# A change to a kernel

A Trainium2 kernel in raw Bass. Each change is traced through the code before it is run; then its result is given, and at the end why.

## The inputs

From the reference program:

~~~python
D_MODEL = 1024
BATCH = 1
SEQ = 256
DEPTH = 2
EPS = 1e-6
ROPE_THETA = 500000.0
Q_BLOCK = 128
D_FF = 2816
NEG_BIG = -1e30
FORCE_SCORE = 1e9
A_HEADS = 6
A_Q_RANK = 192
A_KV_RANK = 128
A_NOPE = 64
A_ROPE = 32
A_V = 64
B_HEADS = 6
B_KV_GROUPS = 2
B_HPG = B_HEADS // B_KV_GROUPS
B_DH = 64
B_ROT = B_DH // 4
CMP_LEN = 32
CMP_STRIDE = 16
SLC_LEN = 64
SLC_TOPN = 16
WINDOW = 512
C_HEADS = 4
C_DH = 32
C_ROT = C_DH // 4
MIX_WIDTH = A_HEADS * A_V + B_HEADS * B_DH + C_HEADS * 2 * C_DH
A_COLS = A_Q_RANK + A_KV_RANK + A_ROPE
B_COLS = B_HEADS * B_DH + 6 * B_KV_GROUPS * B_DH + 3 * B_HEADS
C_COLS = 3 * C_HEADS * 2 * C_DH
IN_COLS = A_COLS + B_COLS + C_COLS
DEPTH_2 = 1
D_MIX = 2 * D_MODEL
D_SSD = D_MIX // 2
D_SC = D_MIX - D_SSD
SSD_HEADDIM = 64
SSD_HEADS = D_SSD // SSD_HEADDIM
SSD_GROUPS = 4
SSD_HPG = SSD_HEADS // SSD_GROUPS
SSD_STATE = 128
SSD_CONV = 4
D_XBC = D_SSD + 2 * SSD_GROUPS * SSD_STATE
CHUNK = 128
SC_GROUPS = 16
SC_CONV = 3
N_META = 16
TOP_K = 2
def setup_inputs(seed=0):
    out = dict(first_inputs(seed))
    for name, value in second_inputs(seed + 1).items():
        if name != "x":
            out[name + "_2"] = value
    return out
def setup_inputs(seed=0):
    import zlib
    import numpy as np
    out = dict(_drawn_inputs(seed))
    spreads = {}
    factors = {'mla_q_norm': 6.252,
     'mla_kv_norm': 6.299,
     'nsa_pe_k': 5.56,
     'diff_sub_norm': 3.485,
     'ssd_conv_b_2': 2.965,
     'ssd_norm_2': 3.706,
     'sc_norm_2': 3.328,
     'norm_ffn_2': 3.145,
     'router_group_b_2': 4.363,
     'router_expert_b_2': 4.185,
     'norm_final_2': 2.833}
    for name, (base, spread) in spreads.items():
        noise = np.random.default_rng([zlib.crc32(name.encode()), seed]).standard_normal(out[name].shape)
        drawn = base * np.exp(spread * noise) if base else spread * noise
        out[name] = jnp.asarray(drawn.astype(out[name].dtype))
    for name, factor in factors.items():
        out[name] = (out[name] * factor).astype(out[name].dtype)
    return out
~~~

## The kernel

This version passes the check below. Parts that the changes do not touch are left out, as marked.

~~~python
from contextlib import ExitStack
import numpy as np
import concourse.bass as bass
from concourse import mybir
F32 = mybir.dt.float32
F32R = mybir.dt.float32r
BF16 = mybir.dt.bfloat16
I32 = mybir.dt.int32
ALU = mybir.AluOpType
ACT = mybir.ActivationFunctionType
AX = mybir.AxisListType.X
P = 128
D = 1024
KT = D // P
T = 256
META = 16
TT = T + META
# ... lines 18 to 39 left out
DE = 512
# ... lines 41 to 74 left out
    def rotation(rows, heads, width, start, half, shift=0, out=None):
# ... lines 76 to 110 left out
class Marks:
    def __init__(self, sem, names):
        self.sem, self.names, self.next = sem, list(names), 0
    def inc(self, name):
        assert self.names[self.next % len(self.names)] == name, (name, self.names[self.next % len(self.names)])
        self.next += 1
        return 1
    def at(self, name, round_=0):
        return round_ * len(self.names) + (self.names.index(name) + 1)
def build(nc, a, out):
    ctx = ExitStack()
    with ctx:
        def sb(name, shape, dt=F32):
            return ctx.enter_context(nc.sbuf_tensor(name, shape, dt))
        def sem(name):
            return ctx.enter_context(nc.semaphore(name))
# ... lines 127 to 129 left out
        X = sb("X", [P, KT, TT])
        TMP = sb("TMP", [P, KT, TT])
# ... lines 132 to 137 left out
        HH = sb("HH", [P, 2, TT], F32R)
        HL = sb("HL", [P, 2, TT], F32R)
        K = sb("K", [P, K_COLS])
        GC = sb("GC", [P, 96])
        CW = sb("CW", [P, 104])
# ... lines 143 to 153 left out
        YS = sb("YS", [P, 2, 12])
# ... lines 155 to 160 left out
        psum = ctx.enter_context(nc.psum_tensor("psum", [P, 8, 512], F32))
        parts = {"one": arena, "two": arena, "moe": arena}
        def own(part, name, shape, dt=F32):
            size = 4
            for s in shape[1:]:
                size *= s
            if dt == BF16:
                size //= 2
            t = nc.alloc_sbuf_tensor_at(name, shape, dt, offset=parts[part])
            parts[part] += (size + 31) // 32 * 32
            return t
# ... lines 172 to 200 left out
        MX = own("one", "MX", [P, 2, 3])
        SUMS = own("one", "SUMS", [P, HEADS, 2])
# ... lines 203 to 240 left out
        DTX = own("two", "DTX", [P, 8, 48])
# ... lines 242 to 252 left out
        parts["moe"] = XS_AT
        RT = own("moe", "RT", [P, 2, 128])
        PX = own("moe", "PX", [P, 32])
        PLAN = own("moe", "PLAN", [P, 4], I32)
        POS0 = own("moe", "POS0", [P, 2])
        POSQ = own("moe", "POSQ", [P, 2])
        POSB = own("moe", "POSB", [P, T])
        SEL = own("moe", "SEL", [P, 2, P])
# ... lines 261 to 267 stand in the diff
        GAINL = own("moe", "GAINL", [P, D])
        WRG = own("moe", "WRG", [P, KT, 20])
        assert parts["moe"] <= RAW_AT
        parts["moe"] = RAW_AT
        raw_x = raw + [own("moe", f"unit_raw{i}", [P, UNIT]) for i in range(3, 8)]
        assert parts["moe"] <= parts["two"]
        parts["moe"] = arena
        XTK = own("moe", "XTK", [P, 2, D])
        YTH = own("moe", "YTH", [P, D], F32R)
        YTL = own("moe", "YTL", [P, D], F32R)
        assert parts["moe"] <= YH_AT
        parts["moe"] = YH_AT
        high_x = high + [own("moe", "unit_high3", [P, UNIT], F32R)]
        low_x = low + [own("moe", "unit_low3", [P, UNIT], F32R)]
        assert parts["moe"] <= XS_AT
        UTF = TMP[:, :, :].rearrange("p k t -> p (k t)")[:, 0:2 * D].rearrange("p (t d) -> p t d", t=2)
        OTOK = UTF
# ... lines 285 to 314 left out
        gains_in = sem("gain_rows_in")
# ... lines 316 to 320 left out
        def used(g, c):
            return 3 * g + (c + 4)
# ... lines 323 to 327 left out
        def split_high(act, g, c, w=UNIT):
# ... lines 329 to 331 left out
            act.activation(high[s][:, 0:w], raw[s][:, 0:w], ACT.Copy).then_inc(unit_high, 1)
# ... lines 333 to 343 left out
        SEQ = slice(META, TT)
        CASTS = ((id_b, K_ID), (tri_b, K_TRI), (one_b, K_ONE), (maskT_b, K_MASKT))
        def late_norm_pool(pool, i):
# ... lines 347 to 353 left out
            pool.tensor_tensor(TMP[:, 0:2, SEQ], TMP[:, 0:2, SEQ], TMP[:, 4:6, SEQ], ALU.add).then_inc(summed, 1)
# ... lines 355 to 360 left out
        def late_norm_act(act, i, gain, free=None, unit=None):
# ... lines 362 to 370 left out
            for half in range(2):
                k = slice(4 * half, 4 * half + 4)
                act.activation(TMP[:, k, SEQ], X[:, k, SEQ], ACT.Square).then_inc(squares, 1)
        def late_std_act(act, i):
            act.wait_ge(stat, i + 1)
            act.activation(STD[:, SEQ], psum[:, 6, SEQ], ACT.Sqrt, scale=1.0 / D, bias=eps[:, :]).then_inc(std, 1)
# ... lines 377 to 451 left out
        def mlp_act(act, f, i, g, c0, trig=False):
# ... lines 453 to 455 left out
            def high_step(it, dst=HH):
                act.wait_ge(h_ready, f * STEPS + it + 1)
                act.activation(dst[:, :, 0:T], H[:, :, 0:T], ACT.Copy).then_inc(h_high, 1)
# ... lines 459 to 467 left out
            if trig:
# ... lines 469 to 472 left out
                act.activation(COS[:, :, :], COS[:, :, :], ACT.Sin, scale=-1.0, bias=quarter[:, :]).then_inc(tables, 1)
            act.wait_ge(unit_used, used(g, c0 + 4))
            high_step(1)
            with act.Fori(2, STEPS - 1) as it:
# ... lines 477 to 480 left out
                act.wait_ge(unit_used, used(g + it, c0 + 1))
# ... lines 482 to 488 left out
        def mlp_dve(dve, f, i, g, c0, vectors=False):
            def gate(g_, c):
                dve.wait_ge(unit_used, used(g_, c))
                dve.tensor_tensor(SG[:, :, 0:T], two(psum[:, G_BANK, :]), RSTD2, ALU.mult).then_inc(gate_scaled, 1)
            def product(g_, c, it, first=False):
# ... lines 494 to 496 left out
                dve.wait_ge(unit_used, used(g_, c))
# ... lines 498 to 542 left out
        def mlp_residual(dve, f, g, c, i=None, gain=None):
            for j in range(4):
                if j < 3:
                    dve.wait_ge(bank_done, 3 * f + (j + 1))
                else:
                    dve.wait_ge(unit_used, used(g, c))
                dve.scalar_tensor_tensor(out=X[:, 2 * j:2 * j + 2, SEQ], in0=two(psum[:, j, :]), scalar=0.5,
                                         in1=X[:, 2 * j:2 * j + 2, SEQ], op0=ALU.mult, op1=ALU.add).then_inc(x_ready, 1)
# ... lines 551 to 566 left out
        pe_marks = Marks(sem("mixer_pe"), ["stat", "kpe", "rot0", "uq0", "uq1", "uq2", "rot1", "nope", "ra", "mla_v", "s0", "s1", "rot2",
# ... lines 568 to 572 left out
        act_marks = Marks(sem("mixer_act"), ["sq", "std", "lam", "uq0", "uq1", "uq2", "nope", "mla_v", "e0", "e1", "h1e", "pt0", "pt1", "e2",
# ... lines 574 to 577 left out
        dve_marks = Marks(sem("mixer_dve"), ["p0", "p1", "cqn", "lam_in", "p2", "p3", "kpe", "rot0", "rot1", "p4", "ra", "blocks", "p5",
# ... lines 579 to 583 left out
        pool_marks = Marks(sem("mixer_pool"), ["cos0", "cos1", "kpe", "qcos", "stacks_k", "stacks_v", "cos2", "cos3", "cos4"])
# ... lines 585 to 936 left out
        def mixer_act(act, l, g):
            def high_of(n):
                split_high(act, g, C1 + n, UNIT if n < PROJ_UNITS else OUT_WIDTH[n - PROJ_UNITS] if n < PROJ_UNITS + OUT_UNITS else UNIT)
            def weights(h):
                act.wait_ge(DM.sem, DM.at(f"m{h}", l))
                for t, (c0, c1) in enumerate(((0, P), (P, 3 * P))):
                    ins = act.activation(PROB[:, h % 2, c0:c1], PROB[:, h % 2, c0:c1], ACT.Exp, bias=MX[:, h % 2, t:t + 1],
                                         scale=-1.0, accum_out=SUMS[:, h, t:t + 1])
# ... lines 945 to 971 left out
            for n in range(3):
                act.wait_ge(PM.sem, PM.at(f"uq{n}", l))
                act.activation(QA[:, 2 * n:2 * n + 2, :], two(psum[0:96, 4 + n, :]), ACT.Copy).then_inc(AM.sem, AM.inc(f"uq{n}"))
# ... lines 975 to 1003 left out
            act.activation(VB[:, :, 256:512], two(psum[:, 2, :]), ACT.Copy).then_inc(AM.sem, AM.inc("vb_c"))
# ... lines 1005 to 1029 left out
            act.activation(VB[:, :, 0:256], two(psum[:, 3, :]), ACT.Copy).then_inc(AM.sem, AM.inc("vb_b"))
# ... lines 1031 to 1072 left out
        def mixer_dve(dve, l, g, i):
            def low_of(n):
                split_low(dve, g, C1 + n, UNIT if n < PROJ_UNITS else OUT_WIDTH[n - PROJ_UNITS] if n < PROJ_UNITS + OUT_UNITS else UNIT)
            def projected(j):
                dve.wait_ge(unit_used, used(g, C1 + j))
# ... lines 1078 to 1088 left out
            def maxima(h):
# ... lines 1090 to 1092 left out
                for t, (c0, c1, m0) in enumerate(((0, P, K_MASK.start), (P, 3 * P, K_ZERO.start))):
                    ins = dve.tensor_tensor_reduce(out=PROB[:, h % 2, c0:c1], in0=psum[:, b, c0:c1], in1=K[:, m0:K_MASK.stop],
                                                   scale=-head_of(h)[4], scalar=3e38, op0=ALU.add, op1=ALU.min,
                                                   accum_out=MX[:, h % 2, t:t + 1])
# ... lines 1097 to 1142 left out
            def out_low(mark, ready, k0, n, bank):
                dve.wait_ge(AM.sem, AM.at(ready, l))
                dve.tensor_tensor(UL[:, k0:k0 + n, SEQ], psum[:, bank, 0:n * T].rearrange("p (k t) -> p k t", k=n),
                                  UH[:, k0:k0 + n, SEQ].bitcast(F32), ALU.subtract).then_inc(DM.sem, DM.inc(mark))
# ... lines 1147 to 1311 left out
            for j in range(4):
                if j < 3:
                    dve.wait_ge(PM.sem, PM.at(f"x{j}", l))
                else:
                    dve.wait_ge(unit_used, used(g, C3 - 1))
# ... lines 1317 to 1356 left out
        G2 = BLOCK1_UNITS // 3
        ZU, XU, SU, WU, EU = 0, 4, 12, 24, 32
        N6 = 3 * LAYERS
        W_ORDER = (4, 5, 6, 7, 0, 1, 2, 3)
# ... lines 1361 to 1367 stand in the diff
                   + ["gc0", "xs7", "tok0", "decays", "sq0", "gc1", "tok1", "lt10", "lt11", "lt12", "sc_std0", "sq1", "lt13",
                      "sch0", "gc2", "sc_std1", "sq2", "tok2", "ystd1", "sch1", "gc3", "uhy1", "lt20", "lt21", "lt22", "lt23",
                      "sc_std2", "sq3", "sch2", "sc_std3", "ystd2", "sch3", "uhy2"]
                   + ["xt0", "ss", "u_std", "xt1", "g_exp", "t_exp"])
        EM = Marks(sem("hybrid_dve"), ["m_r", "wdt_l", "rs", "u0", "u1", "rs_t", "ul0", "ul1", "rstd0"]
                   + [x for j in range(8) for x in [f"x{j}"] + (["dt_raw", "dt_abs"] if j == 1 else []) + (["dt_r"] if j == 5 else [])]
# ... lines 1374 to 1381 stand in the diff
        STATE_B = ((6, 7), (4, 5))
        CB_B = {1: 7, 2: 6}
        def banks(pair):
# ... lines 1385 to 1414 left out
        def hybrid_pe(pe):
# ... lines 1416 to 1534 left out
            def after_half(h):
# ... lines 1536 to 1539 left out
                elif h == 3:
                    pe.wait_ge(HM.sem, HM.at("dA"))
# ... lines 1542 to 1547 left out
                elif h == 5:
                    pe.wait_ge(EM.sem, EM.at("cums"))
                    pe.wait_ge(HM.sem, HM.at("xdec0"))
# ... lines 1551 to 1565 left out
                elif h == 15:
                    pe.wait_ge(EM.sem, EM.at("yt1"))
                    pe.wait_ge(HM.sem, HM.at("xdec1"))
# ... lines 1569 to 1585 left out
            for i in range(12):
# ... lines 1587 to 1602 left out
                for m in range(2):
                    for k in range(KT):
                        w = slice(k * 256 + m * P, k * 256 + m * P + P)
                        if kind == 2:
                            mm = mm3(pe, psum[:, pair, m * T:(m + 1) * T], high[s][:, w], low[s][:, w], UNH[:, k, SEQ], UNL[:, k, SEQ],
# ... lines 1608 to 1614 left out
            def to_tokens(k):
                pe.wait_ge(residual, k // 2 + 1)
                for n in range(2):
                    mm = pe.transpose(psum[:, 4 + 2 * n + k // 4, (k % 4) * P:(k % 4) * P + P],
# ... lines 1619 to 1625 stand in the diff
                c, r = WU + u, W_ORDER[u]
                s = c % 3
                unit_ready(pe, G2, c)
# ... lines 1629 to 1635 left out
                for d in range(KT):
                    for a_ in range(2):
                        k = 2 * r + a_
                        xh, xl = (UH[:, k, SEQ], UL[:, k, SEQ]) if k < 8 else (YH[:, k - 8, :], YL[:, k - 8, :])
                        w = slice(a_ * D + d * P, a_ * D + d * P + P)
                        mm = mm3(pe, psum[:, d // 2, (d % 2) * T:(d % 2 + 1) * T], high[s][:, w], low[s][:, w], xh, xl,
# ... lines 1642 to 1655 stand in the diff
                for m in (2 * j, 2 * j + 1):
                    ins = act.activation(XS[:, m, :], XS[:, m, :], ACT.Silu, bias=CW[:, 64 + m:65 + m])
                ins.then_inc(BM.sem, BM.inc(f"xs{j}"))
            def silu_z(half):
                act.wait_ge(unit_used, used(G2, 2 * half + 1))
                act.wait_ge(EM.sem, EM.at("rs_t"))
                for n in range(2):
                    ins = act.activation(ZS[:, n, half * 512:half * 512 + 512], psum[:, 2 * half + n, :], ACT.Silu, scale=RSK[:, n:n + 1])
                ins.then_inc(BM.sem, BM.inc(f"z{half}"))
            act.wait_ge(small2_in, SMALLS2 * 16)
            act.activation(YTOK[0:META, :], METAN[0:META, :], ACT.Square, accum_out=MSS[0:META, 0:1])
            act.drain()
            act.activation(MSS[0:META, 1:2], MSS[0:META, 0:1], ACT.Sqrt, scale=1.0 / D, bias=eps[0:META, :]).then_inc(BM.sem, BM.inc("m_std"))
            act.activation(WDTH[:, :, :], WDT[:, :, :], ACT.Copy).then_inc(BM.sem, BM.inc("wdt_h"))
            act.wait_ge(QM.sem, QM.at("stat"))
            act.activation(STD[:, SEQ], psum[:, 6, 0:T], ACT.Sqrt, scale=1.0 / D, bias=eps2[:, :]).then_inc(BM.sem, BM.inc("std"))
            act.wait_ge(EM.sem, EM.at("m_r"))
            act.activation(METAN[0:META, :], METAN[0:META, :], ACT.Copy, scale=MSS[0:META, 2:3]).then_inc(BM.sem, BM.inc("m_n"))
            split_high(act, G2, 2)
            split_high(act, G2, 3)
            for half in range(2):
                act.wait_ge(EM.sem, EM.at(f"u{half}"))
                act.activation(UNH[:, 4 * half:4 * half + 4, :], UN[:, 4 * half:4 * half + 4, :], ACT.Copy).then_inc(BM.sem, BM.inc(f"uh{half}"))
# ... lines 1679 to 1681 left out
            act.activation(SG[:, 0, 0:T], psum[:, 5, 0:T], ACT.Sqrt, scale=1.0 / D, bias=eps[:, :]).then_inc(BM.sem, BM.inc("std0"))
# ... lines 1683 to 1688 left out
            for j in range(8):
                act.wait_ge(unit_used, used(G2, XU + j))
                for m in range(2):
                    ins = act.activation(XS[:, 2 * j + m, :], psum[:, bank_of(j) + m, 0:TT], ACT.Copy,
                                         scale=CW[:, 48 + 2 * j + m:49 + 2 * j + m])
                ins.then_inc(BM.sem, BM.inc(f"x{j}"))
                split_high(act, G2, XU + j + 3)
                if j == 0:
                    act.wait_ge(QM.sem, QM.at("dt_t"))
                    act.activation(DTT[0:16, :], psum[0:16, 7, 0:TT], ACT.Copy).then_inc(BM.sem, BM.inc("dtt"))
                else:
                    silu_xs(j - 1)
                if j == 4:
                    act.wait_ge(EM.sem, EM.at("dt_abs"))
                    act.activation(DTX[:, 3, :], DTX[:, 3, :], ACT.Exp, scale=-1.0).then_inc(BM.sem, BM.inc("dt_exp"))
# ... lines 1704 to 1722 left out
            def y_std(n):
                if n == 1:
                    act.wait_ge(HM.sem, HM.at("yz1"))
                else:
                    act.wait_ge(EM.sem, EM.at("yz2"))
                for gq in range(4):
                    act.activation(XDT[:, gq * 256:gq * 256 + 256], YTOK[:, gq * 256:gq * 256 + 256], ACT.Square,
                                   accum_out=YS[:, n - 1, gq:gq + 1])
# ... lines 1731 to 1746 left out
            def short_square(j):
                act.wait_ge(EM.sem, EM.at(f"sc{j}"))
                act.activation(SQ[:, :, :], YSC[:, 2 * j:2 * j + 2, :], ACT.Square).then_inc(BM.sem, BM.inc(f"sq{j}"))
            def short_high(j):
                act.wait_ge(EM.sem, EM.at(f"scn{j}"))
                act.activation(YH[:, 2 * j:2 * j + 2, :], YSC[:, 2 * j:2 * j + 2, :], ACT.Copy).then_inc(BM.sem, BM.inc(f"sch{j}"))
            for i in range(12):
                j, kind = divmod(i, 3)
                c, pair = SU + i, 2 * (i % 2)
                if kind == 0:
                    act.wait_ge(unit_used, used(G2, c))
                    if j >= 2:
                        act.wait_ge(EM.sem, EM.at(f"scn{j - 2}"))
                    act.activation(SG[:, :, :], psum[:, pair:pair + 2, 0:TT], ACT.Copy).then_inc(BM.sem, BM.inc(f"gc{j}"))
# ... lines 1761 to 1822 left out
        def hybrid_dve(dve):
            dve.memset(DTX[:, :, :], 0.0)
            dve.wait_ge(BM.sem, BM.at("m_std"))
            dve.reciprocal(MSS[0:META, 2:3], MSS[0:META, 1:2]).then_inc(EM.sem, EM.inc("m_r"))
# ... lines 1827 to 1829 left out
            dve.reciprocal(RSTD[:, SEQ], STD[:, SEQ]).then_inc(EM.sem, EM.inc("rs"))
# ... lines 1831 to 1852 left out
            for j in range(8):
# ... lines 1854 to 1874 left out
                if j == 5:
                    dve.wait_ge(HM.sem, HM.at("dt_s"))
                    dve.reciprocal(DTX[:, 4, :], DTX[:, 4, :]).then_inc(EM.sem, EM.inc("dt_r"))
            def scaled_tokens(n):
                w = CHUNKS[n][1]
                dve.wait_ge(BM.sem, BM.at(f"tok{n}"))
                if n == 0:
                    dve.wait_ge(HM.sem, HM.at("dA"))
                elif n == 1:
                    dve.wait_ge(HM.sem, HM.at("xdec0"))
                else:
                    dve.wait_ge(QM.sem, QM.at("y1"))
                    dve.wait_ge(HM.sem, HM.at("xdec1"))
# ... lines 1888 to 1893 left out
            def summed_outputs(n):
# ... lines 1895 to 1897 left out
                dve.wait_ge(HM.sem, HM.at(f"xd{n}"))
# ... lines 1899 to 1933 left out
            for i in range(12):
# ... lines 1935 to 1938 left out
                elif kind == 1:
                    if j == 0:
                        dve.wait_ge(HM.sem, HM.at("res"))
                    dve.wait_ge(BM.sem, BM.at(f"gc{j}"))
                    dve.wait_ge(unit_used, used(G2, c))
# ... lines 1944 to 1956 left out
                else:
                    dve.wait_ge(unit_used, used(G2, c))
                    dve.tensor_tensor(YSC[:, 2 * j:2 * j + 2, :], CV[:, :, SEQ], two(psum[:, pair, :]), ALU.mult).then_inc(EM.sem, EM.inc(f"sc{j}"))
# ... lines 1960 to 1984 left out
                elif i == 7:
                    dve.wait_ge(QM.sem, QM.at("s1"))
                    dve.wait_ge(HM.sem, HM.at("sdec"))
# ... lines 1988 to 2014 left out
            dve.memset(SELT[:, :].bitcast(F32), 0.0)
            dve.memset(RT[:, :, :], 0.0)
# ... lines 2017 to 2022 stand in the diff
                else:
                    dve.wait_ge(unit_used, used(G2, WU + 7))
                dve.tensor_tensor(X[:, 2 * j:2 * j + 2, SEQ], two(psum[:, j, :]), X[:, 2 * j:2 * j + 2, SEQ], ALU.add).then_inc(residual, 1)
        def hybrid_pool(pool):
            pool.wait_ge(squares, 2 * N6 + 1)
            pool.tensor_tensor(FOLD[:, 0:2, :], TMP[:, 0:2, SEQ], TMP[:, 2:4, SEQ], ALU.add)
            pool.wait_ge(squares, 2 * N6 + 2)
            pool.tensor_tensor(FOLD[:, 2:4, :], TMP[:, 4:6, SEQ], TMP[:, 6:8, SEQ], ALU.add)
# ... lines 2031 to 2034 left out
            pool.tensor_tensor(X[:, :, SEQ], X[:, :, SEQ], H[:, 0:1, 0:T].to_broadcast([P, KT, T]), ALU.mult).then_inc(HM.sem, HM.inc("res"))
            _, dt, dA, e, s1, s2, p, neg = (DTX[:, n, :] for n in (0, 1, 2, 3, 4, 5, 6, 7))
            pool.wait_ge(BM.sem, BM.at("a_exp"))
            pool.tensor_scalar(s1, e, 2.0, None, ALU.add).then_inc(HM.sem, HM.inc("dt_s"))
# ... lines 2039 to 2059 left out
            pool.tensor_scalar(dA, neg, -1.0, None, ALU.mult).then_inc(HM.sem, HM.inc("dA"))
            def decayed(n):
# ... lines 2062 to 2067 left out
                pool.tensor_tensor(per_head(XDEC, w), per_head(XDT, w), col(5, n, w), ALU.mult).then_inc(HM.sem, HM.inc(f"xdec{n}"))
            def skipped(n):
                pool.wait_ge(EM.sem, EM.at(f"xdt{n}"))
                pool.tensor_tensor(per_head(XTOK, P), per_head(XTOK, P), ROWS2[:, 2, :].unsqueeze(2).to_broadcast([P, 16, 64]), ALU.mult)\
                    .then_inc(HM.sem, HM.inc(f"xd{n}"))
# ... lines 2073 to 2076 left out
            pool.tensor_tensor(per_head(STATE, P), per_head(STATE, P), col(6, 1, P), ALU.mult).then_inc(HM.sem, HM.inc("sdec"))
            pool.wait_ge(EM.sem, EM.at("yt1"))
            pool.tensor_tensor(YTOK[:, :], YTOK[:, :], ZS[:, 0, :], ALU.mult).then_inc(HM.sem, HM.inc("yz1"))
# ... lines 2080 to 2082 left out
        GROUPS, PER_GROUP = 4, 4
# ... lines 2084 to 2088 left out
        selected = sem("expert_selected")
# ... lines 2090 to 2103 left out
        hh4 = HH[:, :, :].rearrange("p m t -> p (m t)")[:, 0:DE].rearrange("p (m s) -> p m s", m=4)
        hl4 = HL[:, :, :].rearrange("p m t -> p (m t)")[:, 0:DE].rearrange("p (m s) -> p m s", m=4)
# ... lines 2106 to 2123 left out
        def expert_high(act, q, g, e, free=None):
            act.wait_ge(raw_loaded[(e + 3) % RAWS], 48 * q + 16 * (e // RAWS + 1))
            act.wait_ge(unit_used, 3 * g + (EU + e) if free is None else free)
            act.activation(high_x[e % SPLITS][:, :], raw_x[(e + 3) % RAWS][:, :], ACT.Copy).then_inc(unit_high, 1)
        def expert_low(dve, g, e):
            dve.wait_ge(unit_high, 3 * g + (EU + e + 1))
            dve.tensor_tensor(low_x[e % SPLITS][:, :], raw_x[(e + 3) % RAWS][:, :], high_x[e % SPLITS][:, :].bitcast(F32),
                              ALU.subtract).then_inc(unit_low, 1)
# ... lines 2132 to 2142 left out
        def first_loads_sp(sp):
            sp.wait_ge(ssd_over, 1)
            sp.dma_start(GAINF[:, :], a["norm_ffn_2_row"].to_broadcast([P, D])).then_inc(gains_in, 16)
            sp.dma_start(GAINL[:, :], a["norm_final_2"].to_broadcast([P, D])).then_inc(gains_in, 16)
            for unit in list(expert_order())[0:5]:
                expert_load(sp, 0, *unit)
        def expert_sp(sp):
            order = list(expert_order())
            def load_some(q, group, units):
                g = G2 + q * (PASS_UNITS // 3)
                for unit in units:
                    sp.wait_ge(unit_low, 3 * g + (EU + unit_of(*unit) - RAWS + 4))
                    expert_load(sp, group, *unit)
            for e, c in ((5, EU - 2), (6, EU - 1), (7, EU - 1)):
                sp.wait_ge(unit_low, 3 * G2 + c + 4)
                expert_load(sp, 0, *order[e])
            with sp.Fori(0, GROUPS - 1) as q:
                load_some(q, q, order[RAWS:])
                load_some(q + 1, q + 1, order[:RAWS])
            load_some(GROUPS - 1, GROUPS - 1, order[RAWS:])
            sp.wait_ge(EM.sem, EM.at("plan"))
            extra = sp.value_load(PLAN[0:1, 0:1], min_val=0, max_val=1)
            group = sp.value_load(PLAN[0:1, 1:2], min_val=0, max_val=3)
            load_some(GROUPS, group, order[:AHEAD])
            with sp.If(extra > 0):
# ... lines 2168 to 2177 stand in the diff
            pe.matmul(psum[:, 2, 4:8], tri_b[:, :], OH[:, 1, :], start=False, stop=True, skip_group_check=True)
# ... lines 2179 to 2212 stand in the diff
            def c(n, m=None):
                return RT[:, :, n:(n + 1 if m is None else m)]
            def wide(n):
                return c(n).to_broadcast([P, 2, 4])
            tie = K[:, K_TIE].unsqueeze(1).to_broadcast([P, 2, 4])
            def first_max(values, m, eq, m2, onehot):
                dve.tensor_reduce(c(m), values, AX, ALU.max)
# ... lines 2220 to 2224 left out
                dve.tensor_reduce(c(m2), c(eq, eq + 4), AX, ALU.max)
                dve.drain()
                return dve.tensor_tensor(c(onehot, onehot + 4), c(eq, eq + 4), wide(m2), ALU.is_equal)
            dve.wait_ge(gains_in, 32)
# ... lines 2229 to 2246 stand in the diff
            dve.drain()
# ... lines 2248 to 2276 stand in the diff
            dve.tensor_reduce(c(23), c(24, 28), AX, ALU.add)
            four = "p n (g e) -> p n g e"
            dve.tensor_tensor(c(40, 56).rearrange(four, g=4), c(4, 20).rearrange(four, g=4),
# ... lines 2280 to 2282 left out
            dve.tensor_reduce(c(56, 60), c(40, 56).rearrange("p n (g e) -> p n e g", g=4), AX, ALU.add)
            dve.drain()
            dve.tensor_tensor(RT[:, :, 23], RT[:, :, 23], RS[:, 2:4], ALU.mult)
# ... lines 2286 to 2293 left out
            dve.tensor_tensor(c(84), c(62), c(60), ALU.subtract).then_inc(EM.sem, EM.inc("t_sub"))
            expert_low(dve, G2, 2)
# ... lines 2296 to 2304 left out
            dve.drain()
            dve.tensor_tensor(c(92, 96), c(80, 84), wide(86), ALU.mult)
            dve.drain()
# ... lines 2308 to 2313 stand in the diff
                dve.tensor_scalar(SEL[:, n, :], K[:, K_IOTA], POSQ[:, n:n + 1], RS[:, n:n + 1], ALU.is_equal, ALU.mult)
            dve.drain()
            dve.tensor_scalar(POSQ[:, :], POSQ[:, :], float(P), None, ALU.subtract).then_inc(selected, 1)
# ... lines 2317 to 2322 stand in the diff
                        mm = pe.matmul(psum[:, GATHER_B[half], kk * P:kk * P + P], UTF[:, n, k * P:k * P + P], SEL[:, n, :],
                                       start=(kk == 0 and n == 0), stop=(n == 1), skip_group_check=True)
                mm.then_inc(gathered, 1)
        def evacuate_act(act, q):
            for half in range(2):
                act.wait_ge(gathered, 2 * q + (half + 1))
                act.activation(UH[:, 4 * half:4 * half + 4, 0:P], psum[:, GATHER_B[half], :].rearrange("p (k s) -> p k s", k=4),
                               ACT.Copy).then_inc(ug_high, 1)
# ... lines 2331 to 2341 left out
                                       start=(part == 0), stop=(part == 1), skip_group_check=True)
                mm.then_inc(scattered, 1)
        def add_dve(dve, q, n):
# ... lines 2345 to 2350 stand in the diff
                    e = unit_of(j, kind, u)
                    s = e % SPLITS
                    pe.wait_ge(unit_low, 3 * g + (EU + e + 4))
# ... lines 2354 to 2365 left out
            def down(g, j, q):
                pe.wait_ge(h_low, (4 * q + (EB + j)) + 1)
                for u in range(2):
                    e = unit_of(j, 2, u)
                    s = e % SPLITS
                    pe.wait_ge(unit_low, 3 * g + (EU + e + 4))
# ... lines 2372 to 2381 left out
            with pe.Fori(0, passes) as q:
# ... lines 2383 to 2385 left out
                pe.wait_ge(EM.sem, EM.at("comb"))
                for n in range(2):
                    mm = pe.matmul(psum[:, W_B, 0:4], SEL[:, n, :], RT[:, n, 92:96], start=(n == 0), stop=(n == 1))
# ... lines 2389 to 2399 left out
                gather_pe(pe, q + 1)
# ... lines 2401 to 2404 left out
        def expert_act(act):
            def high_step(j, q):
                act.wait_ge(h_trans, 4 * q + (j + 1))
                act.activation(hh4, psum[:, T_B, :].rearrange("p (m s) -> p m s", m=4), ACT.Copy).then_inc(h_high, 1)
            def silu_step(j, q, g):
                if j:
# ... lines 2411 to 2416 stand in the diff
                expert_high(act, q, g, 3)
                silu_step(0, q, g)
                for j in range(1, PER_GROUP):
                    base = unit_of(j, 0, 0)
                    for d in range(4):
                        expert_high(act, q, g, base + d)
                    high_step(j - 1, q)
                    silu_step(j, q, g)
                    for d in range(4, 6):
                        expert_high(act, q, g, base + d)
                for d in range(2):
                    expert_high(act, q, g, unit_of(3, 2, d))
                evacuate_act(act, q + 1)
                high_step(3, q)
                for d in range(AHEAD):
                    expert_high(act, q, g, PASS_UNITS + d)
                act.wait_ge(unit_used, used(g, EU + unit_of(3, 2, 1)))
                act.activation(halves(YTH[:, :]), psum[:, Y_B:Y_B + 2, :], ACT.Copy).then_inc(y_high, 1)
            for n in range(2):
                act.wait_ge(added, 2 * passes + (n + 1))
                act.activation(psum[:, 0:2, :], halves(XTK[:, n, :]), ACT.Square, accum_out=SS[:, n, 0:1])
                act.drain()
                act.activation(RS[:, 2 + n:3 + n], SS[:, n, 0:1], ACT.Sqrt, scale=1.0 / D, bias=eps[:, :]).then_inc(final_sq, 1)
        def expert_dve(dve):
# ... lines 2441 to 2444 left out
            def product(g, j, q):
                dve.wait_ge(silu, (4 * q + (EB + j)) + 1)
                dve.wait_ge(unit_used, used(g, EU + unit_of(j, 1, 1)))
# ... lines 2448 to 2508 left out
        def start_small_sp(sp):
            sp.wait_ge(mixer_free, LAYERS + 1)
            sp.dma_start(METAN[0:META, :], a["meta_tokens_2"]).then_inc(small2_in, 16)
# ... lines 2512 to 2530 left out
        def start_act_program(act):
# ... lines 2532 to 2542 left out
            for j in range(2):
                act.activation(X[:, 2 * j:2 * j + 2, SEQ], two(psum[:, 1 + j, :]), ACT.Copy).then_inc(x_ready, 1)
# ... lines 2545 to 2549 left out
            act.activation(CW[:, :], psum[:, 0, P:P + 104], ACT.Copy).then_inc(start_act, 1)
            act.drain()
        def start_dve_program(dve):
# ... lines 2553 to 2581 left out
            for j in range(2, 4):
                dve.tensor_copy(X[:, 2 * j:2 * j + 2, SEQ], two(psum[:, 1 + j, :])).then_inc(x_ready, 1)
# ... lines 2584 to 2658 left out
        def _(pool):
            pool.wait_ge(consts_in, 32)
            with pool.Fori(0, LAYERS) as l:
                late_norm_pool(pool, 3 * l)
                late_norm_pool(pool, 3 * l + 1)
# ... lines 2664 to 2669 stand in the diff
TILED = ("ffn1_norm", "mix_norm", "ffn2_norm", "norm_mix_2", "norm_ffn_2", "ssd_norm_2",
         "sc_norm_2", "ssd_conv_b_2", "final_norm")
def views(a):
# ... lines 2673 to 2706 left out
~~~

## The check

Each version is built for the chip and then run in the instruction-level simulator with its race detector on. The run must end, and the outputs must be finite and agree with the reference within bounds. A version can fail by a data race, a semaphore race, a deadlock, NaN or inf, wrong values, a read of memory that it has not written, or a refusal by the build. The simulator fills memory that was never written with NaN and refuses most reads of bytes that still belong to an earlier tile.

## Change 1, to the kernel above

~~~diff
--- before.py
+++ after.py
@@ -261,7 +261,6 @@
         SELT = own("moe", "SELT", [P, T], F32R)
         WSLOT = own("moe", "WSLOT", [P, 4])
         OH = own("moe", "OH", [P, 2, 4], BF16)
-        LGT = own("moe", "LGT", [P, T])
         SS = own("moe", "SS", [P, 2, 2])
         RS = own("moe", "RS", [P, 4])
         GAINF = own("moe", "GAINF", [P, D])
@@ -1361,7 +1360,7 @@
         QM = Marks(sem("hybrid_pe"), ["stat", "meta_t", "sum0", "rs_t", "dt_t", "dt", "tok0", "cum", "s0", "tok1", "l10", "l11", "l12",
                                       "sc_stat0", "l13", "y1", "s1", "sc_stat1", "tok2", "f1", "l20", "l21", "l22", "l23", "sc_stat2",
                                       "y2", "sc_stat3", "f2", "out0", "out1", "out2",
-                                      "x_t0", "x_t1", "router", "counts", "position_b"])
+                                      "x_t0", "x_t1", "counts", "position_b"])
         BM = Marks(sem("hybrid_act"), ["m_std", "wdt_h", "std", "m_n", "uh0", "uh1", "z0", "std0", "xg", "z1"]
                    + [x for j in range(8) for x in [f"x{j}"] + (["dtt"] if j == 0 else [f"xs{j - 1}"])
                       + (["dt_exp", "a_exp"] if j == 4 else [])]
@@ -1374,8 +1373,8 @@
                    + ["xdt0", "h0", "cums", "sc0", "state0", "xdt1", "h1", "mt10", "mt11", "mt12", "sc1", "scn0", "sc_low0", "mt13",
                       "yo1", "yt1", "h2", "state1", "sc2", "scn1", "sc_low1", "yn1", "xdt2", "uly1", "h3", "mt20", "mt21", "mt22", "mt23",
                       "sc3", "scn2", "sc_low2", "yo2", "yt2", "yz2", "scn3", "yn2", "sc_low3", "uly2"]
-                   + ["logits_t", "ss_sum", "group", "g_sub", "plan", "position", "t_sub", "comb"])
-        HM = Marks(sem("hybrid_pool"), ["res", "dt_s", "dA", "xdec0", "xdec1", "xd1", "sdec", "yz1", "xd2"])
+                   + ["ss_sum", "group", "g_sub", "position", "plan", "t_sub", "comb"])
+        HM = Marks(sem("hybrid_pool"), ["res", "dt_s", "dA", "xdec0", "xdec1", "xd1", "sdec", "yz1", "xd2", "utf"])
         TOK_B = (4, 5)
         L_B = {1: (4, 5, 6, 4), 2: (7, 4, 5, 7)}
         DIAG_B, OFF_B, FEAT_B = (4, 5), (6, 7), (4, 5)
@@ -1619,7 +1618,9 @@
                                       X[:, k, META + n * P:META + n * P + P], K[:, K_ID])
                 if k == 3:
                     mm.then_inc(QM.sem, QM.inc("x_t0"))
-                mm = pe.matmul(psum[0:20, 0, 0:T], WRG[:, k, :], X[:, k, SEQ], start=(k == 0), stop=(k == KT - 1))
+                for n in range(2):
+                    mm = pe.matmul(psum[:, 0, n * 20:n * 20 + 20], X[:, k, META + n * P:META + n * P + P], WRG[:, k, :],
+                                   start=(k == 0 and n == 0), stop=(k == KT - 1), skip_group_check=True)
                 if k == KT - 1:
                     mm.then_inc(QM.sem, QM.inc("x_t1"))
             for u in range(8):
@@ -1642,14 +1643,17 @@
                                  start=(u == 0 and d % 2 == 0 and a_ == 0), stop=True)
                     if u == 7 and d % 2 and d < KT - 1:
                         mm.then_inc(QM.sem, QM.inc(f"out{d // 2}"))
+                    if u == 7 and d == 5:
+                        for n in range(4):
+                            to_tokens(n)
                 mm.then_inc(unit_used, 1)
                 if u == 0:
                     pe.wait_ge(EM.sem, EM.at("yo2"))
                     short_stat(3, 6)
                 if u == 2:
                     features(2)
-            for k in range(KT):
-                to_tokens(k)
+            for n in range(4, KT):
+                to_tokens(n)
         def hybrid_act(act):
             def silu_xs(j):
                 act.wait_ge(EM.sem, EM.at(f"x{j}"))
@@ -2017,6 +2021,7 @@
             dve.memset(PX[:, :], 0.0)
             dve.tensor_tensor(WRG[:, :, :], WR[:, :, :], GC[:, 64:72].unsqueeze(2).to_broadcast([P, KT, 20]), ALU.mult)
             w_low(dve, 7)
+            expert_low(dve, G2, 0)
             for j in range(4):
                 if j < 3:
                     dve.wait_ge(QM.sem, QM.at(f"out{j}"))
@@ -2168,10 +2173,6 @@
                 load_some(GROUPS, group, order[AHEAD:])
                 load_some(GROUPS + 1, group, order[:AHEAD])
         def router_pe(pe):
-            pe.wait_ge(EM.sem, EM.at("logits_t"))
-            for n in range(2):
-                mm = pe.transpose(psum[:, 1, n * 20:n * 20 + 20], LGT[0:20, n * P:n * P + P], K[0:20, 0:20])
-            mm.then_inc(QM.sem, QM.inc("router"))
             pe.wait_ge(EM.sem, EM.at("group"))
             pe.matmul(psum[:, 2, 0:4], tri_b[:, :], OH[:, 0, :], start=True, stop=True, skip_group_check=True)
             pe.matmul(psum[:, 2, 4:8], one_b[:, :], OH[:, 0, :], start=False, stop=False, skip_group_check=True)
@@ -2179,34 +2180,32 @@
             pe.matmul(psum[:, 2, 8:12], one_b[:, :], OH[:, 0, :], start=False, stop=False, skip_group_check=True)
             pe.matmul(psum[:, 2, 8:12], one_b[:, :], OH[:, 1, :], start=False, stop=True, skip_group_check=True)\
               .then_inc(QM.sem, QM.inc("counts"))
-            pe.wait_ge(BM.sem, BM.at("xt1"))
-            gather_pe(pe, 0)
+            pe.wait_ge(EM.sem, EM.at("position"))
             for n in range(2):
                 mm = pe.matmul(psum[:, 3, n * P:n * P + P], POS0[:, n:n + 1].to_broadcast([P, P]), K[:, K_ID],
                                start=(n == 0), stop=True, skip_group_check=True)
             mm.then_inc(QM.sem, QM.inc("position_b"))
+            pe.wait_ge(BM.sem, BM.at("xt1"))
+            gather_pe(pe, 0)
         def router_act(act):
+            expert_high(act, 0, G2, 0, used(G2, EU - 2))
             act.wait_ge(QM.sem, QM.at("x_t0"))
             for n in range(2):
                 ins = act.activation(XTK[:, n, 0:512], psum[:, 4 + 2 * n, :], ACT.Copy)
             ins.then_inc(BM.sem, BM.inc("xt0"))
             for n in range(2):
                 act.activation((sg_flat, h_flat)[n], psum[:, 4 + 2 * n, :], ACT.Square, accum_out=SS[:, n, 0:1])
-            expert_high(act, 0, G2, 0, used(G2, EU - 2))
+            expert_high(act, 0, G2, 1, used(G2, EU - 1))
             act.wait_ge(QM.sem, QM.at("x_t1"))
-            for n in range(2):
-                ins = act.activation((hh4, hl4)[n].rearrange("p m s -> p (m s)"), psum[:, 5 + 2 * n, :], ACT.Square, accum_out=SS[:, n, 1:2])
-            ins.then_inc(BM.sem, BM.inc("ss"))
+            act.activation(hh4.rearrange("p m s -> p (m s)"), psum[:, 5, :], ACT.Square, accum_out=SS[:, 0, 1:2])\
+               .then_inc(BM.sem, BM.inc("ss"))
             act.wait_ge(EM.sem, EM.at("ss_sum"))
             act.activation(RS[:, 2:4], RS[:, 0:2], ACT.Sqrt, scale=1.0 / D, bias=eps[:, :]).then_inc(BM.sem, BM.inc("u_std"))
-            for n in range(2):
-                ins = act.activation(XTK[:, n, 512:D], psum[:, 5 + 2 * n, :], ACT.Copy)
-            ins.then_inc(BM.sem, BM.inc("xt1"))
-            expert_high(act, 0, G2, 1, used(G2, EU - 1))
+            act.activation(XTK[:, 0, 512:D], psum[:, 5, :], ACT.Copy).then_inc(BM.sem, BM.inc("xt1"))
             act.wait_ge(EM.sem, EM.at("g_sub"))
             act.activation(RT[:, :, 24:28], RT[:, :, 24:28], ACT.Exp).then_inc(BM.sem, BM.inc("g_exp"))
+            expert_high(act, 0, G2, 2)
             evacuate_act(act, 0)
-            expert_high(act, 0, G2, 2)
             act.wait_ge(EM.sem, EM.at("t_sub"))
             act.activation(RT[:, :, 84:85], RT[:, :, 84:85], ACT.Exp).then_inc(BM.sem, BM.inc("t_exp"))
         def router_dve(dve):
@@ -2229,18 +2228,20 @@
             dve.wait_ge(BM.sem, BM.at("xt0"))
             for n in range(2):
                 dve.tensor_tensor(UTF[:, n, 0:512], XTK[:, n, 0:512], GAINF[:, 0:512], ALU.mult)
-            expert_low(dve, G2, 0)
             dve.wait_ge(QM.sem, QM.at("x_t1"))
-            dve.tensor_copy(LGT[0:20, :], psum[0:20, 0, 0:T]).then_inc(EM.sem, EM.inc("logits_t"))
+            dve.tensor_copy(XTK[:, 1, 512:D], psum[:, 7, :])
+            dve.drain()
+            dve.tensor_tensor_reduce(out=hl4.rearrange("p m s -> p (m s)"), in0=XTK[:, 1, 512:D], in1=XTK[:, 1, 512:D], scale=1.0, scalar=0.0,
+                                     op0=ALU.mult, op1=ALU.add, accum_out=SS[:, 1, 1:2])
+            dve.drain()
             dve.wait_ge(BM.sem, BM.at("ss"))
             dve.tensor_tensor(RS[:, 0:2], SS[:, :, 0], SS[:, :, 1], ALU.add).then_inc(EM.sem, EM.inc("ss_sum"))
             dve.drain()
             dve.wait_ge(BM.sem, BM.at("u_std"))
             dve.reciprocal(RS[:, 0:2], RS[:, 2:4])
             dve.drain()
-            dve.wait_ge(QM.sem, QM.at("router"))
             for n in range(2):
-                dve.scalar_tensor_tensor(out=RT[:, n, 0:20], in0=psum[:, 1, n * 20:n * 20 + 20], scalar=RS[:, n:n + 1],
+                dve.scalar_tensor_tensor(out=RT[:, n, 0:20], in0=psum[:, 0, n * 20:n * 20 + 20], scalar=RS[:, n:n + 1],
                                          in1=RB20[:, :], op0=ALU.mult, op1=ALU.add)
             dve.drain()
             first_max(c(0, 4), 20, 28, 22, 32)
@@ -2248,29 +2249,30 @@
             dve.tensor_copy(OH[:, :, :], c(32, 36)).then_inc(EM.sem, EM.inc("group"))
             dve.tensor_tensor(c(24, 28), c(0, 4), wide(20), ALU.subtract).then_inc(EM.sem, EM.inc("g_sub"))
             dve.tensor_tensor(c(108, 112), c(32, 36), K[:, K_IDX].unsqueeze(1).to_broadcast([P, 2, 4]), ALU.mult)
-            dve.wait_ge(BM.sem, BM.at("xt1"))
-            for n in range(2):
-                dve.tensor_tensor(UTF[:, n, 512:D], XTK[:, n, 512:D], GAINF[:, 512:D], ALU.mult)
+            dve.drain()
+            dve.tensor_reduce(c(102), c(108, 112), AX, ALU.add)
+            dve.drain()
+            dve.tensor_scalar(c(103), c(102), -1.0, float((GROUPS - 1) * P), ALU.mult, ALU.add)
             dve.wait_ge(QM.sem, QM.at("counts"))
             dve.tensor_tensor(c(104, 108), psum[:, 2, 0:8].rearrange("p (n f) -> p n f", n=2), c(32, 36), ALU.mult)
+            dve.drain()
+            dve.tensor_reduce(c(100), c(104, 108), AX, ALU.add)
+            dve.drain()
+            dve.scalar_tensor_tensor(out=c(101), in0=c(100), scalar=float(P), in1=c(103), op0=ALU.is_gt, op1=ALU.mult)
+            dve.scalar_tensor_tensor(out=c(104), in0=c(100), scalar=-1.0, in1=c(102), op0=ALU.add, op1=ALU.add)
+            dve.drain()
+            dve.tensor_tensor(POSQ[:, :], RT[:, :, 101], RT[:, :, 104], ALU.add)
+            dve.tensor_tensor(POS0[:, :], RT[:, :, 101], RT[:, :, 104], ALU.add).then_inc(EM.sem, EM.inc("position"))
+            select(dve)
             dve.tensor_scalar(PX[:, 0:4], psum[:, 2, 8:12], float(P), None, ALU.is_gt)
             dve.drain()
-            dve.tensor_reduce(c(100), c(104, 108), AX, ALU.add)
-            dve.tensor_reduce(c(102), c(108, 112), AX, ALU.add)
             dve.tensor_tensor(PX[:, 4:8], PX[:, 0:4], K[:, K_IDX], ALU.mult)
             dve.drain()
-            dve.tensor_scalar(c(101), c(100), float(P), None, ALU.is_gt)
-            dve.tensor_scalar(c(103), c(102), -1.0, float((GROUPS - 1) * P), ALU.mult, ALU.add)
-            dve.scalar_tensor_tensor(out=c(104), in0=c(100), scalar=-1.0, in1=c(102), op0=ALU.add, op1=ALU.add)
             dve.tensor_reduce(PX[:, 8:10], PX[:, 0:8].rearrange("p (n f) -> p n f", n=2), AX, ALU.add)
             dve.drain()
-            dve.tensor_tensor(c(101), c(101), c(103), ALU.mult)
             dve.tensor_copy(PLAN[:, 0:1], PX[:, 8:9])
             dve.tensor_scalar(PLAN[:, 1:2], PX[:, 9:10], 1.0 / P, None, ALU.mult)
             dve.drain().then_inc(EM.sem, EM.inc("plan"))
-            dve.tensor_tensor(POSQ[:, :], RT[:, :, 101], RT[:, :, 104], ALU.add)
-            dve.tensor_tensor(POS0[:, :], RT[:, :, 101], RT[:, :, 104], ALU.add).then_inc(EM.sem, EM.inc("position"))
-            select(dve)
             expert_low(dve, G2, 1)
             evacuate_dve(dve, 0)
             dve.wait_ge(BM.sem, BM.at("g_exp"))
@@ -2308,6 +2310,12 @@
             dve.tensor_tensor(c(92, 96), c(88, 92), c(92, 96), ALU.add).then_inc(EM.sem, EM.inc("comb"))
             dve.wait_ge(QM.sem, QM.at("position_b"))
             dve.tensor_copy(POSB[:, :], psum[:, 3, 0:T]).then_inc(y_low, 1)
+        def router_pool(pool):
+            pool.wait_ge(gains_in, 32)
+            pool.wait_ge(BM.sem, BM.at("xt1"))
+            for n in range(2):
+                ins = pool.tensor_tensor(UTF[:, n, 512:D], XTK[:, n, 512:D], GAINF[:, 512:D], ALU.mult)
+            ins.then_inc(HM.sem, HM.inc("utf"))
         def select(dve):
             dve.drain()
             for n in range(2):
@@ -2317,6 +2325,8 @@
         def gather_pe(pe, q):
             pe.wait_ge(selected, q + 1)
             for half in range(2):
+                if half and isinstance(q, int):
+                    pe.wait_ge(HM.sem, HM.at("utf"))
                 for kk in range(4):
                     k = 4 * half + kk
                     for n in range(2):
@@ -2345,6 +2355,7 @@
             dve.wait_ge(scattered, 2 * q + (n + 1))
             return dve.tensor_tensor(halves(XTK[:, n, :]), psum[:, SCATTER_B[n]:SCATTER_B[n] + 2, :], halves(XTK[:, n, :]), ALU.add)
         def expert_pe(pe):
+            pe.wait_ge(EM.sem, EM.at("plan"))
             passes = GROUPS + pe.value_load(PLAN[0:1, 0:1], min_val=0, max_val=1)
             def projection(bank, g, j, kind):
                 for u in range(2):
@@ -2411,6 +2422,7 @@
                     act.wait_ge(h_ready, 4 * q + (EB + j))
                 act.wait_ge(unit_used, used(g, EU + unit_of(j, 0, 1)))
                 act.activation(sg_flat, psum[:, G_B, :], ACT.Silu).then_inc(silu, 1)
+            act.wait_ge(EM.sem, EM.at("plan"))
             passes = GROUPS + act.value_load(PLAN[0:1, 0:1], min_val=0, max_val=1)
             with act.Fori(0, passes) as q:
                 g = G2 + 8 * q
@@ -2664,6 +2676,7 @@
                 mixer_pool(pool, l)
                 late_norm_pool(pool, 3 * l + 2)
             hybrid_pool(pool)
+            router_pool(pool)
 STACKED = {"ffn1_wg": 0, "ffn1_wu": 0, "ffn1_wd": 0, "ffn2_wg": 0, "ffn2_wu": 0, "ffn2_wd": 0, "w_in": 0, "w_out": 0,
            "mla_w_uq": 0, "mla_w_ukv": 0, "nsa_phi_k1": 0, "nsa_phi_v1": 0, "nsa_phi_k2": 0, "nsa_phi_v2": 0,
            "w_in_2": 0, "w_out_2": 0, "router_group_w_2": 0, "router_expert_w_2": 0, "x": 0}
~~~

### Trace

1. Hunks, in order.
 - LGT (1024 bytes) leaves the moe area; SS, RS, GAINF, GAINL and WRG move down.
 - Marks: QM loses "router". EM loses "logits_t" and puts "position" before "plan". HM gains "utf".
 - `to_tokens`: the router matmul now gives token-major logits in bank 0, columns 0 to 39.
 - PE, u=7: `to_tokens(0..3)` runs after d=5, and 4 to 7 after the loop.
 - DVE: `expert_low(dve, G2, 0)` moves before the residual loop.
 - `router_pe`: LGT transposes go; position_b (bank 3) precedes the gather.
 - `router_act`: `expert_high` 0, 1 and 2 move; the n=1 half of Square and of the XTK copy goes to DVE.
 - `router_dve`: bank 7 copy and reduce, reordered position arithmetic, `select` before the plan.
 - New `router_pool` writes UTF columns 512 to D; `gather_pe` waits "utf" on half 1; PE and ACT wait "plan".

2. Marks order. ACT emits xt0, ss, u_std, xt1, g_exp, t_exp, which matches the unchanged list. DVE emits ss_sum, group, g_sub, position, plan, t_sub, comb, which matches the new list. PE emits out2 at d=5, then x_t0 inside `to_tokens(3)`, x_t1, counts, position_b. Pool emits utf after xd2. No assertion in `Marks.inc` fires.

3. PE at u=7. Does the inserted call damage `mm`? `to_tokens` has its own local `mm`; after d=7 the outer one is the d=7 matmul, so `mm.then_inc(unit_used, 1)` still marks unit 31. The out2 increment is attached before the call.

4. Deadlock around the inserted call. `to_tokens(0)` waits residual 1 and `to_tokens(2)` residual 2. DVE reaches residual j=0 after `w_low(7)` and `expert_low(0)`. That low part waits unit_high for expert 0, which ACT gives after `used(G2, EU - 2)`, unit 30, completed at u=6. So PE at u=7 depends only on PE at u=6. Residual j=0 and 1 need out0 and out1, posted at d=1 and d=3. PE then runs d=6, 7 and posts unit 31; residual j=3 waits on that, and `to_tokens(6)` waits residual 4. No cycle.
 ACT also needs raw_loaded for slot 3, loaded by `first_loads_sp` after `ssd_over`. The line that increments `ssd_over` is left out; the printed lines give no dependence of it on the residuals.

5. Split slots. Expert 0 uses high_x[0], last holder unit 30 (30 % 3 = 0), awaited. Expert 1 uses slot 1, last holder unit 31, awaited with `used(G2, EU - 1)`; ACT has taken x_t0 by then, and PE goes on to unit 31 without needing ACT. Expert 2 uses slot 2, unit 29; its default wait 3*G2+EU+2 equals unit 30 used. `expert_low` follows unit_high, so the low slots inherit the order.

6. Bank 0. The first router matmul clears bits of a bank holding out d=0, 1. Has DVE read it? `pe.wait_ge(residual, k // 2 + 1)` with k=0 waits for the increment on that very read. With start only at k=0, n=0, the n=1 columns have clear bits and are overwritten, then accumulate; the Trainium skill's PSUM page states this for groups on disjoint columns of one bank. d=6, 7 accumulate in bank 3, where no clear occurs. The sum over k for token block n is X^T·WRG, a [128, 20] block, which is what `scalar_tensor_tensor` reads at `n * 20`.

7. Banks 4 to 7. Transposes for k<4 write banks 4 and 6, for k≥4 banks 5 and 7. ACT reads 4 and 6 after x_t0 while PE writes 5 and 7. Afterwards ACT reads 5 and DVE reads 7, both after x_t1. DVE reads bank 0 after x_t1 too. No shared bank there.

8. XTK written during u=7. XTK lies in the arena below YH_AT, so are SSD buffers still live? x_t0 follows residual 2, which follows all of DVE's earlier work, and features(2) and short_stat(3) precede u=7 on PE. The remaining W work, d=6 and 7 of u=7, reads UH and UL; UH is itself reused by `evacuate_act`, so it cannot share XTK's place.

9. Half n=1 of the squares. DVE copies bank 7 to XTK, drains, reduces XTK with itself into SS[:, 1, 1:2], drains, then waits "ss" for SS[:, 0, 1:2]. Both reduce inputs are in SBUF, so the rule of one PSUM input holds. SS[:, n, 0:1] precede "ss" on ACT. hl4 serves only as scratch.

10. Pool's reads. `pool.wait_ge(BM.sem, BM.at("xt1"))` names an ACT mark, yet XTK[:, 1, 512:D] is written by DVE. Is it ordered? DVE's copy and drain precede "ss_sum"; ACT runs `act.wait_ge(EM.sem, EM.at("ss_sum"))` before the instruction that posts xt1. The chain covers the DVE half. GAINF has gains_in 32. The utf increment sits on the second Pool instruction; every core finishes its first share before its second, so it covers both. All operands are SBUF.

11. Gather. Half 0 reads UTF columns 0 to 511, written by DVE before `selected`; half 1 waits utf, since q is the integer 0. In the loop q + 1 is taken as a loop expression; a Python int there would only repeat a satisfied wait. XTK's later adds follow `scattered`, after the gather.

12. Position arithmetic. c(102) is reduced from c(108,112) after a drain, c(103) follows a drain; c(104,108) is drained before c(100), which is drained before c(101) = (c100 > 128)·c103 and c(104) = c100 − 1 + c102. POSQ and POS0 sum them after another drain. These are the old formulas. `select` alters POSQ only; position_b reads POS0.

13. Bank 2 after `select`. `dve.tensor_scalar(PX[:, 0:4], psum[:, 2, 8:12], ...)` now runs after `selected` has let PE gather. Could PE write bank 2 then? position_b is in bank 3; the gather writes GATHER_B, whose definition is left out. Nothing printed places it on bank 2. The gather also waits for xt1, which posts ACT's last read of bank 5, a wait that would fit banks among 4 to 7. Everything after the gather stands behind PE's new "plan" wait, which follows the read. This place stays open on the unseen constant alone.

14. Plan readers. PE and ACT load PLAN after "plan"; SP already did. That mark rides a drain after the PLAN writes. ACT's `expert_high(2)` before `evacuate_act` needs raw slot 5, among the first five loads, and no DVE step, so DVE's `evacuate_dve` is not starved. "t_sub" comes later on both sides.

15. Space shrinks by 1024 bytes. RT through WRG totals about 13 KiB from XS_AT, within the 16·272·4 = 17408 bytes of XS, if XS is [P, 16, TT] as its indices suggest, so the shift reaches no other live buffer.

16. Weighing. No certain fault was found. The riskiest new access is Pool's read of the DVE-written XTK half, closed by ACT's "ss_sum" wait ahead of xt1. The residue is the bank 2 read against GATHER_B, which would be a bank race if it named bank 2. The version is expected to pass.

Verdict before the run: it passes the check (chance of passing: 80 in 100).

### Result

The version passed the check.

## Why change 1 passed

A near version failed with a data race:

~~~text
PsumBankConflict: PSUM bank conflict (core 0): PE WRITE(psum) and the earlier Activation READ(psum) both use PSUM bank 5, partitions 0-31, and nothing orders them: the earlier instruction is Activation instruction #748 and engine PE is only synchronized with Activation instructions through #747.
Prior Instruction I-7133 : ACT Activation out=[dt.float32@XTK_123_set+512:[[2048, 128], [1, 512]]] in=[dt.float32@psum_set+2560:[[4096, 128], [1, 512]], 0, 1, 0] func=ActivationFunctionType.Copy  update:S[hybrid_act]++1
[cut]
~~~

From that version to this one:

~~~diff
--- before.py
+++ after.py
@@ -2186,4 +2186,5 @@
                                start=(n == 0), stop=True, skip_group_check=True)
             mm.then_inc(QM.sem, QM.inc("position_b"))
+            pe.wait_ge(BM.sem, BM.at("xt1"))
             gather_pe(pe, 0)
         def router_act(act):
~~~

The easiest place to break is the hand-over of PSUM bank 5 from ACT to PE. ACT's last read of it is `act.activation(XTK[:, 0, 512:D], psum[:, 5, :], ACT.Copy)`, which posts "xt1". The gather that follows writes `psum[:, GATHER_B[half], ...]`; `GATHER_B` is not printed.

The near version lacks only `pe.wait_ge(BM.sem, BM.at("xt1"))` before `gather_pe(pe, 0)`. Its message names exactly that copy, Activation #748, as the unordered earlier read, with PE ordered through #747. That is likely the Sqrt posting "u_std": DVE waits on it before "position" and `selected`, and PE waits on both. The PE instruction is cut. Half 1 also waits for "utf", which Pool posts after its own "xt1" wait, so the conflicting write is likely half 0, which makes bank 5 likely `GATHER_B[0]`.

The base had the wait before its gather too; this change moves the position matmuls ahead of it and keeps it directly before the gather.

The message gives the checker's rule. The Trainium skill's PSUM page says a TensorE write and a ScalarE read of one bank and quadrant at once raise an error, so an actual overlap would harm a chip run (not run). DVE's bank 7 copy precedes `select`, so `selected` orders it.

The trace in hindsight. Step 13 came nearest: it ties the "xt1" wait to "ACT's last read of bank 5", but only as a fit, while pursuing bank 2. Step 16 names Pool's read as riskiest, so the real risk was reached only in part.

Step 4 is false in "depends only on PE at u=6": the residuals also need out0 and out1, posted within u=7 at d=1 and d=3, and expert 0's low part needs its raw load, as the same step goes on to say. The conclusion holds.

The pass settles, for the simulator, step 13's bank 2 doubt and step 4's unseen `ssd_over` line. Step 8's claim that UH "cannot share XTK's place" and step 15's shape of XS rested on left-out lines.

To carry over. When PSUM evacuations are split among engines and matmuls are reordered, check that the last reader of each bank to be reused is awaited by PE before the first write; a wait reached only by the second half does not cover the first.
